# Attention softmax denominators: folded row sums split into two F32R parts, with the value matmuls and bank evacuation reordered around job boundaries

A Trainium2 kernel in Tile, reviewed for correctness before it was run.

## The reference

~~~python
import jax
import jax.numpy as jnp
from jax import lax
import numpy as np
D_MODEL = 1024
BATCH = 1
SEQ = 2048
DEPTH = 1
DEC_BATCH = 1
DEC_SEQ = 512
PAST_LEN = 128
GRID_W = 64
Q_BLOCK = 128
ROPE_THETA = 10000.0
EPS = 1e-6
A_HEADS = 8
A_KV_HEADS = 2
A_HEAD_DIM = 64
A_WIDTH = A_HEADS * A_HEAD_DIM
B_HEADS = 8
B_NOPE = 64
B_ROPE = 32
B_V = 64
B_Q_RANK = 384
B_KV_RANK = 256
B_WIDTH = B_HEADS * B_V
IN_SIZES = (A_HEADS * A_HEAD_DIM, A_KV_HEADS * A_HEAD_DIM, A_KV_HEADS * A_HEAD_DIM, A_WIDTH,
            B_Q_RANK, B_KV_RANK, B_ROPE, B_WIDTH, D_MODEL, D_MODEL)
IN_WIDTH = sum(IN_SIZES)
kernel_name = 'hybrid_gqa_mla_encoder'
def _split_points():
    pts, acc = [], 0
    for s in IN_SIZES[:-1]:
        acc += s
        pts.append(acc)
    return pts
def rms_norm(x, g):
    xf = x.astype(jnp.float32)
    y = xf * lax.rsqrt(jnp.mean(xf * xf, axis=-1, keepdims=True) + EPS)
    return (y * g.astype(jnp.float32)).astype(x.dtype)
def axial_rope_tables(n, d_rot):
    rows = n // GRID_W
    row_ids = jnp.repeat(jnp.arange(rows, dtype=jnp.float32), GRID_W)
    col_ids = jnp.tile(jnp.arange(GRID_W, dtype=jnp.float32), rows)
    d_axis = d_rot // 2
    inv = ROPE_THETA ** (-jnp.arange(0, d_axis, 2, dtype=jnp.float32) / d_axis)
    ang = jnp.concatenate([row_ids[:, None] * inv, col_ids[:, None] * inv], axis=-1)
    return jnp.cos(ang), jnp.sin(ang)
def apply_rope(x, cos, sin):
    half = x.shape[-1] // 2
    xf = x.astype(jnp.float32)
    x1, x2 = xf[..., :half], xf[..., half:]
    c = cos[None, :, None, :]
    s = sin[None, :, None, :]
    return jnp.concatenate([x1 * c - x2 * s, x2 * c + x1 * s], axis=-1).astype(x.dtype)
def block_attention(q, k, v, scale):
    bsz, n, h, dk = q.shape
    g = k.shape[2]
    r = h // g
    nb = n // Q_BLOCK
    qb = q.reshape(bsz, nb, Q_BLOCK, g, r, dk).transpose(1, 0, 2, 3, 4, 5)
    def one_block(qblk):
        s = jnp.einsum('bqgrd,bkgd->bgrqk', qblk, k, preferred_element_type=jnp.float32) * scale
        p = jax.nn.softmax(s, axis=-1).astype(v.dtype)
        return jnp.einsum('bgrqk,bkgd->bqgrd', p, v)
    o = lax.map(one_block, qb)
    return o.transpose(1, 0, 2, 3, 4, 5).reshape(bsz, n, h, v.shape[-1])
def encoder_layer(x, c, cos_a, sin_a, cos_b, sin_b, ada_w, ada_b, pre_g, post_g, w_in,
                  a_q_g, a_k_g, b_q_g, b_q_up, b_kv_g, b_kv_up, a_out, b_out, w_o):
    bsz, n, _ = x.shape
    mod = jax.nn.silu(c) @ ada_w + ada_b
    shift, scale, gate = jnp.split(mod[:, None, :], 3, axis=-1)
    h = rms_norm(x, pre_g) * (1.0 + scale) + shift
    aq, ak, av, ag, bq, bkv, bkr, bg, ma, mb = jnp.split(h @ w_in, _split_points(), axis=-1)
    qa = apply_rope(rms_norm(aq.reshape(bsz, n, A_HEADS, A_HEAD_DIM), a_q_g), cos_a, sin_a)
    ka = apply_rope(rms_norm(ak.reshape(bsz, n, A_KV_HEADS, A_HEAD_DIM), a_k_g), cos_a, sin_a)
    va = av.reshape(bsz, n, A_KV_HEADS, A_HEAD_DIM)
    ya = block_attention(qa, ka, va, A_HEAD_DIM ** -0.5).reshape(bsz, n, A_WIDTH) * jax.nn.silu(ag)
    qb = (rms_norm(bq, b_q_g) @ b_q_up).reshape(bsz, n, B_HEADS, B_NOPE + B_ROPE)
    qb = jnp.concatenate([qb[..., :B_NOPE], apply_rope(qb[..., B_NOPE:], cos_b, sin_b)], axis=-1)
    kv = (rms_norm(bkv, b_kv_g) @ b_kv_up).reshape(bsz, n, B_HEADS, B_NOPE + B_V)
    kr = apply_rope(bkr.reshape(bsz, n, 1, B_ROPE), cos_b, sin_b)
    kb = jnp.concatenate([kv[..., :B_NOPE], jnp.broadcast_to(kr, (bsz, n, B_HEADS, B_ROPE))], axis=-1)
    vb = kv[..., B_NOPE:]
    yb = block_attention(qb, kb, vb, (B_NOPE + B_ROPE) ** -0.5).reshape(bsz, n, B_WIDTH) * jax.nn.silu(bg)
    merged = jax.nn.sigmoid(ma) * (ya @ a_out) + jax.nn.sigmoid(mb) * (yb @ b_out)
    return x + gate * rms_norm(merged @ w_o, post_g)
def trunk(x, c, ada_w, ada_b, pre_norm_g, post_norm_g, w_in, a_q_norm_g, a_k_norm_g,
          b_q_norm_g, b_q_up, b_kv_norm_g, b_kv_up, a_out, b_out, w_o):
    n = x.shape[1]
    cos_a, sin_a = axial_rope_tables(n, A_HEAD_DIM)
    cos_b, sin_b = axial_rope_tables(n, B_ROPE)
    for l in range(DEPTH):
        x = encoder_layer(x, c, cos_a, sin_a, cos_b, sin_b, ada_w[l], ada_b[l], pre_norm_g[l],
                          post_norm_g[l], w_in[l], a_q_norm_g[l], a_k_norm_g[l], b_q_norm_g[l],
                          b_q_up[l], b_kv_norm_g[l], b_kv_up[l], a_out[l], b_out[l], w_o[l])
    return x
def setup_inputs(seed: int = 0) -> dict:
    key = jax.random.key(seed)
    ks = jax.random.split(key, 20)
    f32 = jnp.float32
    def nrm(k, shape, s):
        return jax.random.normal(k, shape, f32) * s
    def gain(k, d):
        return 1.0 + 0.02 * jax.random.normal(k, (DEPTH, d), f32)
    return {
        'x_prompt': jax.random.normal(ks[0], (BATCH, SEQ, D_MODEL), f32),
        'x_sample': jax.random.normal(ks[1], (DEC_BATCH, DEC_SEQ, D_MODEL), f32),
        'c_prompt': jax.random.normal(ks[2], (BATCH, D_MODEL), f32),
        'c_sample': jax.random.normal(ks[3], (DEC_BATCH, D_MODEL), f32),
        'ada_w': nrm(ks[4], (DEPTH, D_MODEL, 3 * D_MODEL), 0.2 * D_MODEL ** -0.5),
        'ada_b': nrm(ks[5], (DEPTH, 3 * D_MODEL), 0.02),
        'pre_norm_g': gain(ks[6], D_MODEL),
        'post_norm_g': gain(ks[7], D_MODEL),
        'w_in': nrm(ks[8], (DEPTH, D_MODEL, IN_WIDTH), D_MODEL ** -0.5),
        'a_q_norm_g': gain(ks[9], A_HEAD_DIM),
        'a_k_norm_g': gain(ks[10], A_HEAD_DIM),
        'b_q_norm_g': gain(ks[11], B_Q_RANK),
        'b_q_up': nrm(ks[12], (DEPTH, B_Q_RANK, B_HEADS * (B_NOPE + B_ROPE)), B_Q_RANK ** -0.5),
        'b_kv_norm_g': gain(ks[13], B_KV_RANK),
        'b_kv_up': nrm(ks[14], (DEPTH, B_KV_RANK, B_HEADS * (B_NOPE + B_V)), B_KV_RANK ** -0.5),
        'a_out': nrm(ks[15], (DEPTH, A_WIDTH, D_MODEL), A_WIDTH ** -0.5),
        'b_out': nrm(ks[16], (DEPTH, B_WIDTH, D_MODEL), B_WIDTH ** -0.5),
        'w_o': nrm(ks[17], (DEPTH, D_MODEL, D_MODEL), D_MODEL ** -0.5),
    }
def reference(x_prompt, x_sample, c_prompt, c_sample, ada_w, ada_b, pre_norm_g, post_norm_g,
              w_in, a_q_norm_g, a_k_norm_g, b_q_norm_g, b_q_up, b_kv_norm_g, b_kv_up,
              a_out, b_out, w_o):
    y_prompt = trunk(x_prompt, c_prompt, ada_w, ada_b, pre_norm_g, post_norm_g, w_in,
                     a_q_norm_g, a_k_norm_g, b_q_norm_g, b_q_up, b_kv_norm_g, b_kv_up,
                     a_out, b_out, w_o)
    y_sample = trunk(x_sample, c_sample, ada_w, ada_b, pre_norm_g, post_norm_g, w_in,
                     a_q_norm_g, a_k_norm_g, b_q_norm_g, b_q_up, b_kv_norm_g, b_kv_up,
                     a_out, b_out, w_o)
    return (y_prompt, y_sample)
_drawn_inputs = setup_inputs
def setup_inputs(seed=0):
    import zlib
    import numpy as np
    out = dict(_drawn_inputs(seed))
    spreads = {}
    factors = {'pre_norm_g': 8.0,
     'post_norm_g': 8.0,
     'a_q_norm_g': 8.0,
     'a_k_norm_g': 8.0,
     'b_q_norm_g': 8.0,
     'b_kv_norm_g': 8.0}
    for name, (base, spread) in spreads.items():
        noise = np.random.default_rng([zlib.crc32(name.encode()), seed]).standard_normal(out[name].shape)
        drawn = base * np.exp(spread * noise) if base else spread * noise
        out[name] = jnp.asarray(drawn.astype(out[name].dtype))
    for name, factor in factors.items():
        out[name] = (out[name] * factor).astype(out[name].dtype)
    return out
~~~

## The kernel before

This version passed the check below.

Parts that the change does not touch are left out, as marked.

~~~python
import contextlib
import numpy as np
import concourse.bass as bass
import concourse.tile as tile
from concourse import mybir
from concourse.masks import make_identity
F32 = mybir.dt.float32
F32R = mybir.dt.float32r
AF = mybir.ActivationFunctionType
ALU = mybir.AluOpType
AX = mybir.AxisListType
PSUM = bass.MemoryType.PSUM
DRAM = bass.MemoryType.DRAM
P = 128
D = 1024
KD = D // P
NP_TOK = 2048
NS_TOK = 512
NTOK = NP_TOK + NS_TOK
CH = 512
NCH = NTOK // CH
EPS = 1e-6
SC_A = 64 ** -0.5
SC_B = 96 ** -0.5
C_AQ, C_AG, C_BQ, C_BKV, C_BG = 0, 768, 1280, 1664, 1952
def emit(tc, x_prompt, x_sample, c_prompt, c_sample, ada_w, ada_b, pre_g, post_g, w_in,
# ... lines 27 to 48 left out
    def rstd(pool, ss, n, width):
        r = pool.tile([P, width], F32, tag="rs", name=nm("rs"), bufs=4)
        nc.gpsimd.tensor_scalar(out=r, in0=ss, scalar1=1.0 / n, scalar2=EPS, op0=ALU.mult, op1=ALU.add)
        r2 = pool.tile([P, width], F32, tag="rs2", name=nm("rs2"), bufs=4)
        nc.gpsimd.tensor_tensor(out=r2, in0=r, in1=mhalf[:, 0:width], op=ALU.pow)
        return r2
    def rope(pool, ps3, cc, ss, H, d, r, out3):
        hf = d // 2
        t1 = pool.tile([P, H, d], F32, tag="rp1", name=nm("rp1"), bufs=2)
        t2 = pool.tile([P, H, d], F32, tag="rp2", name=nm("rp2"), bufs=2)
# ... lines 59 to 68 left out
    dram_cm = tc.tile_pool(name="dram", bufs=1, space=DRAM)
    const_cm = tc.tile_pool(name="const", bufs=1)
    with dram_cm as dram, const_cm as const:
        def dt(name, *shape):
            return dram.tile(list(shape), F32, name=name)
# ... lines 74 to 89 left out
        ident = const.tile([P, P], F32, name="ident")
        make_identity(nc, ident)
        mhalf = const.tile([P, 8], F32, name="mhalf")
        nc.gpsimd.memset(mhalf, -0.5)
        av = const.tile([P, 8, 2], F32, name="av")
        bv = const.tile([P, 8, 2], F32, name="bv")
# ... lines 96 to 99 left out
class Pool:
    def __init__(self, tc, name, side="left", space=None):
        kw = {"side": side} if space is None else {"space": space}
        self.cm = tc.tile_pool(name=name, bufs=1, reuse_waits="tile", **kw)
        self.pool = self.cm.__enter__()
    def tile(self, *a, **k):
        return self.pool.tile(*a, **k)
    def close(self):
        self.cm.__exit__(None, None, None)
UP_LAG = 8
UP_FILL = 96
STEP_FILL = 12
PART = 4
LEAD = 4
BACK = 2
VW = 130
# ... lines 116 to 118 left out
def in_proj(tc, nc, env):
# ... lines 120 to 127 left out
    def mm_bank():
        return pp.tile([P, CH], F32, tag="mm", name=nm("mm"), bufs=5)
    def tr_bank():
        return pp.tile([P, CH], F32, tag="tr", name=nm("tr"), bufs=3)
    xt = {}
    xbufs, tbufs = [7], [2]
    vec = ip.tile([56, P], F32, name="vec")
# ... lines 135 to 141 left out
    vecT = ip.tile([P, 56], F32, name="vecT")
    nc.vector.tensor_copy(out=vecT, in_=vps[:, 0:56])
    cs = ip.tile([P, 16], F32, name="cs")
# ... lines 145 to 149 left out
    csr = ip.tile([P, 8, 4], F32R, name="csr")
    split(csv, csr[:, :, 0:2], csr[:, :, 2:4])
    comb = ip.tile([4, 2], F32, name="comb")
# ... lines 153 to 159 left out
    def half_w(c0, n, kh, eng=nc.gpsimd):
        raw = ip.tile([P, 4, 384], F32, tag="wraw", name=nm("wraw"), bufs=2)
        dma(raw[:, :, 0:n], e.w_in[0, kh * 512:(kh + 1) * 512, c0:c0 + n].rearrange("(k p) n -> p k n", p=P))
        h = ip.tile([P, 4, 384], F32R, tag="wh", name=nm("wh"), bufs=4)
        l = ip.tile([P, 4, 384], F32R, tag="wl", name=nm("wl"), bufs=4)
# ... lines 165 to 169 left out
    def load_xt(c, tt):
        t = xp[0].tile([P, D], F32, tag="x", name=nm("x"), bufs=xbufs[0])
        dma(t, e.x_rows(c * CH + tt * P, P))
        xt.setdefault(c, []).append(t)
    def ada_load(f):
        w = ada.tile([P, KD, 2, P], F32, tag="raw", name=nm("wada"), bufs=4)
# ... lines 176 to 179 left out
    gq = ip.tile([P, 64], F32, name="gq")
    gk = ip.tile([P, 64], F32, name="gk")
    gbq = ip.tile([P, 384], F32, name="gbq")
    gbk = ip.tile([P, 256], F32, name="gbk")
# ... lines 184 to 199 left out
    b1 = ip.tile([P, 8], F32, name="b1")
    nc.vector.tensor_scalar(out=b1, in0=vecT[:, 40:48], scalar1=1.0, scalar2=None, op0=ALU.add)
    def modulate(f):
        ps = tr_bank()
        w = ada_w[f]
        h, l = (ada.tile([P, KD, 2, P], F32R, tag=t, name=nm("ada"), bufs=2) for t in "hl")
# ... lines 206 to 210 left out
        row = ada.tile([4, 256], F32, tag="row", name=nm("row"), bufs=2)
# ... lines 212 to 219 left out
    def stat(c):
        for tt in range(len(xt.get(c, ())), 4):
            load_xt(c, tt)
        for t in xt[c]:
            ss = ip.tile([P, 2], F32, tag="ss2", name=nm("ss2"), bufs=4)
            for hf in range(2):
                junk = ip.tile([P, CH], F32, tag="junk", name=nm("junk"), bufs=1)
# ... lines 227 to 231 left out
    def prep_steps(c, first):
# ... lines 233 to 235 left out
        hh = pool.tile([P, KD, CH], F32R, tag="hh", name=nm("hh"), bufs=1)
        hl = pool.tile([P, KD, CH], F32R, tag="hl", name=nm("hl"), bufs=1)
# ... lines 238 to 254 left out
    def make_table(c):
        ta = sp[0].tile([P, 4, P], F32, tag="ta", name=nm("ta"), bufs=1)
        dma(ta, e.tab_a[tok0(c):tok0(c) + CH, :].rearrange("(t p) d -> p t d", p=P))
        tb = sp[0].tile([P, 4, 256], F32, tag="tab", name=nm("tb"), bufs=tbufs[0])
# ... lines 259 to 282 left out
    def heads_stat(ps, H):
        sq = sp[0].tile([P, 384], F32, tag="sq", name=nm("sq"), bufs=2)
        nc.scalar.activation(out=sq[:, 0:H * 64], in_=ps[:, 0:H * 64], func=AF.Square)
        ss = sp[0].tile([P, 8], F32, tag="ss8", name=nm("ss8"), bufs=2)
# ... lines 287 to 289 left out
    def rot_tile():
        return sp[0].tile([P, 384], F32, tag="rot", name=nm("rot"), bufs=5)
    def to_fm(tiles, c0, m, dst):
# ... lines 293 to 295 left out
        h = sp[0].tile([P, CH], F32R, tag="oh", name=nm("oh"), bufs=2)
        l = sp[0].tile([P, CH], F32R, tag="ol", name=nm("ol"), bufs=2)
# ... lines 298 to 316 left out
    def proc_a2(w, c):
        tb = tab.pop(c)
        tiles = []
        for tt in range(4):
# ... lines 321 to 327 left out
            v = sp[0].tile([P, 2, 2, 64], F32R, tag="va", name=nm("va"), bufs=2)
# ... lines 329 to 334 left out
    def lat_norm(ps, n, gain, out):
        sq = sp[0].tile([P, 384], F32, tag="sq", name=nm("sq"), bufs=2)
        ss = sp[0].tile([P, 1], F32, tag="ss1", name=nm("ss1"), bufs=4)
# ... lines 338 to 349 left out
    def proc_b2(w, c):
        tb = sp[0].tile([P, 4, 64], F32, tag="tbb", name=nm("tbb"), bufs=tbufs[0])
# ... lines 352 to 363 left out
    def gate_group(c0, n):
        def proc(w, c):
            for f in range(n // P):
# ... lines 367 to 369 left out
                g = ip.tile([P, CH], F32, tag="gt", name=nm("gt"), bufs=2)
# ... lines 371 to 377 left out
    def gate_vec():
        mps = [mm_bank() for _ in range(2)]
        for k in range(KD):
            w, h, l = (xp[0].tile([P, D], t, tag="x", name=nm("wada"), bufs=7) for t in (F32, F32R, F32R))
# ... lines 382 to 386 left out
        row = xp[0].tile([P, D], F32, tag="x", name=nm("mrow"), bufs=7)[0:4, :]
# ... lines 388 to 392 left out
        gpf = ip.tile([P, 2, 8], F32, name="gpf")
# ... lines 394 to 398 left out
        gpr = ip.tile([16, P], F32, name="gpr")
# ... lines 400 to 425 left out
    for n, (si, kind, g) in enumerate(todo):
# ... lines 427 to 468 left out
        if kind == "tm" and (n + 1 == len(todo) or todo[n + 1][1:] == ("gate", gate_groups[0])):
# ... lines 470 to 472 left out
            if si < len(sets) - 1:
# ... lines 474 to 478 left out
                tiles = 0
        if n == len(todo) - 2:
            cur = [mm_bank]
            filler = late_gates(nc, e, fl, lambda: cur[0](), hts[4])
            next(filler)
    ip.close()
    up = Pool(tc, "up", "right")
    def rest(middle):
        with tc.manual_schedule(engines={mybir.EngineType.SP, mybir.EngineType.PE}):
            ups = up_proj(tc, nc, e, up, mm_bank, sets[-1], upws, lk)
# ... lines 489 to 491 left out
            done = UP_FILL
            for n, _ in enumerate(ups):
                if n in (3, 9, 15):
                    middle[0].pop(0)()
                for _ in range(STEP_FILL):
                    next(filler)
                    done += 1
            while done % (3 * KD):
                next(filler)
                done += 1
# ... lines 502 to 504 left out
        return done
    return ha, fl, filler, cur, rest
def gate_dst(e, col):
    if col < C_BG:
        return e.g_s[0][(col - C_AG) // P], True
    if col < C_BG + 512:
        return e.g_s[1][(col - C_BG) // P], True
    j = (col - C_BG - 512) // P
    return e.m_s[j // 8][j % 8], False
def gate_mm(nc, ps, ht, w):
    hh, hl = ht
    i = 0
    for k in range(KD):
        wh, wl = w(k)
        for lt, rt in ((wh, hh), (wh, hl), (wl, hh)):
            nc.tensor.matmul(ps, lhsT=lt, rhs=rt[:, k, :], start=(i == 0), stop=(i == 23))
            i += 1
            yield True
def late_gates(nc, e, fl, bank, ht):
    c = NCH - 1
    cols = [C_AG + i * P for i in range(4)] + [C_BG + i * P for i in range(20)]
    def load(col):
        raws = []
        for kh in range(2):
            raw = fl.tile([P, 4, P], F32, tag="raw", name=e.nm("raw"), bufs=2)
# ... lines 530 to 532 left out
    def tiles():
        return [fl.tile([P, KD, P], F32R, tag=s, name=e.nm("f" + s), bufs=2) for s in "hl"]
    def part(raws, hl, kh):
        h, l = (t[:, 4 * kh:4 * kh + 4, :] for t in hl)
        nc.scalar.copy(out=h, in_=raws[kh])
        nc.gpsimd.tensor_tensor(out=l, in0=raws[kh], in1=e.f32(h), op=ALU.subtract)
    ws = []
    for col in cols[:2]:
# ... lines 541 to 544 left out
    raws = load(cols[2])
    yield True
    for i, col in enumerate(cols):
        h, l = ws.pop(0)
        ps = bank()
        for n, _ in enumerate(gate_mm(nc, ps, ht, lambda k: (h[:, k, :], l[:, k, :]))):
            if i and i + 1 < len(cols):
                if n == 0:
                    ws.append(tiles())
                if n in (PART, PART + 6):
                    part(raws, ws[-1], int(n > PART))
                if n == PART + 10 and i + 2 < len(cols):
                    raws = load(cols[i + 2])
            if n == 23:
                g = fl.tile([P, CH], F32, tag="g", name=e.nm("fg"), bufs=1)
                nc.scalar.copy(out=g, in_=ps)
                e.dma(gate_dst(e, col)[0][:, c * CH:(c + 1) * CH], g)
            yield True
def up_weights(nc, e, pool, raws):
    out = []
    for name, nk, n in (("wqn", 3, CH), ("wqr", 3, 256), ("wkn", 2, CH), ("wkv", 2, CH)):
        out.append([pool.tile([P, nk, n], F32R, name=e.nm(f"{name}{s}")) for s in "hl"])
    wq_n, wq_r, wk_n, wk_v = out
    n = 0
    for src, nk, width, parts in ((e.b_kv_up, 2, 128, ((wk_n, 0, 64), (wk_v, 64, 128))),
                                  (e.b_q_up, 3, 96, ((wq_n, 0, 64), (wq_r, 64, 96)))):
        for k in range(nk):
            rp, tag = raws[n % len(raws)]
            n += 1
            raw = rp.tile([P, 8 * width], F32, tag=tag, name=e.nm("uraw"), bufs=1)
            e.dma(raw, src[0, k * P:(k + 1) * P, :])
            rv = raw.rearrange("p (h e) -> p h e", e=width)
            for dst, a, b in parts:
                d0, d1 = (t[:, k, :].rearrange("p (h d) -> p h d", h=8) for t in dst)
                e.split(rv[:, :, a:b], d0, d1)
    return out
def up_latents(nc, e, pool, tag, src, nk, c):
    t = [pool.tile([P, nk, CH], F32R, tag=f"{tag}{s}", name=e.nm("lat"), bufs=1) for s in "hl"]
# ... lines 583 to 585 left out
def up_proj(tc, nc, e, up, bank, chunks, weights, early=None):
    dma, nm, split, rope, f32 = e.dma, e.nm, e.split, e.rope, e.f32
    wq_n, wq_r, wk_n, wk_v = weights
    def mm3(ps, nk, st, mv):
        i = 0
        for k in range(nk):
            for a, b in ((0, 0), (0, 1), (1, 0)):
                nc.tensor.matmul(ps, lhsT=st(a, k), rhs=mv(b, k), start=(i == 0), stop=(i == 3 * nk - 1))
                i += 1
    def out_fm(ps, dst):
        h = up.tile([P, CH], F32R, tag="uh", name=nm("uh"), bufs=2)
        l = up.tile([P, CH], F32R, tag="ul", name=nm("ul"), bufs=2)
# ... lines 598 to 600 left out
    for c in chunks:
        sl = slice(c * CH, (c + 1) * CH)
        lk = early or up_latents(nc, e, up, "lat", e.lk_s, 2, c)
        if early:
            lq = up_latents(nc, e, up, "lat", e.lq_s, 3, c)
        if c == chunks[0]:
            yield True
        for hp in range(4):
            fs = slice(hp * P, (hp + 1) * P)
            ps = bank()
            mm3(ps, 2, lambda a, k: wk_n[a][:, k, fs], lambda b, k: lk[b][:, k, :])
            out_fm(ps, [s[hp, :, sl] for s in e.bkn_s])
            yield True
        for tt in range(4):
            ts = slice(tt * P, (tt + 1) * P)
            ps = bank()
            mm3(ps, 2, lambda a, k: lk[a][:, k, ts], lambda b, k: wk_v[b][:, k, :])
            v = up.tile([P, 8, 2, 64], F32R, tag="uv", name=nm("uv"), bufs=1)
            split(ps.rearrange("p (h d) -> p h d", d=64), v[:, :, 1, :], v[:, :, 0, :])
            a = c * CH + tt * P
            dma(e.vb_s[a:a + P], f32(v).rearrange("p h s d -> p h (s d)"))
            yield True
        if not early:
            lq = up_latents(nc, e, up, "lat", e.lq_s, 3, c)
            yield True
        for hp in range(4):
            fs = slice(hp * P, (hp + 1) * P)
            ps = bank()
            mm3(ps, 3, lambda a, k: wq_n[a][:, k, fs], lambda b, k: lq[b][:, k, :])
            out_fm(ps, [s[hp, :, sl] for s in e.bqn_s])
            yield True
        tb = up.tile([P, 4, 64], F32, tag="utb", name=nm("utb"), bufs=1)
        t0 = (c % 4) * CH
        dma(tb, e.tab_b[t0:t0 + CH, :].rearrange("(t p) d -> p t d", p=P))
        rts = []
        for tt in range(4):
# ... lines 637 to 639 left out
            rt = up.tile([P, 256], F32, tag="urt", name=nm("urt"), bufs=4)
            rope(up, ps[:, 0:256].rearrange("p (h d) -> p h d", d=32), tb[:, tt, 0:32], tb[:, tt, 32:64],
                 8, 32, None, rt.rearrange("p (h d) -> p h d", d=32))
            rts.append(rt)
            yield True
        for q in range(2):
            ps = bank()
            for tt in range(4):
                nc.tensor.transpose(out=ps[:, tt * P:(tt + 1) * P], in_=rts[tt][:, q * P:(q + 1) * P],
                                    identity=e.ident)
            out_fm(ps, [s[q * P:(q + 1) * P, sl] for s in e.bqr_s])
            yield True
class Job:
    pass
def attention(tc, nc, env, h4):
    e = NS(env)
    dma, nm, f32 = e.dma, e.nm, e.f32
    ha, fl, filler, cur, rest = h4
    kp = Pool(tc, "kp", "left")
    kv = [[], []]
    def kv_tiles(pool, n, tag):
        k1, k2 = (pool.tile([P, n], F32R, name=f"k{s}{tag}") for s in (1, 2))
        vt = pool.tile([P, n // P, VW], F32R, name=f"vt{tag}")
        nc.vector.memset(f32(k2[64:128, :]), 0.0)
        nc.vector.memset(f32(k2[64:65, :]), -1.0)
        nc.vector.memset(f32(vt[:, :, P:VW]), 1.0)
        return k1, k2, vt
    for i in range(2):
        kv[0].append(kv_tiles(kp, NP_TOK, i))
    k3s = []
    for n in (NP_TOK, NS_TOK):
        k3 = kp.tile([P, n], F32R, name=f"k3{n}")
        nc.gpsimd.memset(f32(k3), 0.0)
        nc.gpsimd.memset(f32(k3[64:65, :]), -1.0)
        k3s.append(k3)
    qzs = []
    def zero_q(pool):
        qz = pool.tile([P, CH], F32R, name=nm("qz"))
        nc.vector.memset(f32(qz), 0.0)
        qzs.append(qz)
    zero_q(kp)
    zero_q(kp)
    sel = [kp.tile([P, VW - 64], t, name=f"sel{n}") for n, t in enumerate((F32, F32R))]
    for a in (sel[0], f32(sel[1])):
        nc.vector.memset(a, 0.0)
        nc.vector.memset(a[:, 64:VW - 64], 1.0)
    tops = [[kp.tile([P, 32], F32, name=f"m{s}{n}") for s in "pt"] for n in range(3)]
    for m, _ in tops:
        nc.vector.memset(m, 0.0)
    kcur = {"n": [0, 0]}
    def load_k(br, kvh, smp, post):
        key = (br, kvh, smp)
        if key in kcur:
            return
        t0, n = (NP_TOK, NS_TOK) if smp else (0, NP_TOK)
        sl = slice(t0, t0 + n)
        k1, k2, vt = kv[smp][kcur["n"][smp] % len(kv[smp])]
        kcur["n"][smp] += 1
        rows = slice(64 * (kvh % 2), 64 * (kvh % 2) + 64)
        if br == 0:
# ... lines 700 to 711 left out
        for t in range(0, n // P, 4):
            post(vt[:, t:t + 4, 0:P], vsrc[:, t:t + 4, :])
        if br == 1 and ("k3", smp) not in kcur:
            post(k3s[smp][0:32, :], e.kr_s[0][:, sl])
            kcur["k3", smp] = True
        kcur[key] = (k1, k2, vt)
    def kv_of(br, h):
        return br, h // 4 if br == 0 else h
# ... lines 720 to 723 left out
        rows = slice(64 * (h % 2), 64 * (h % 2) + 64)
        return [s[h // 2, rows, sl] for s in (e.aq_s if br == 0 else e.bqn_s)], \
            [s[32 * h:32 * h + 32, sl] for s in e.bqr_s]
    def start(i, br, h, c):
        j = Job()
        j.br, j.h, j.c = br, h, c
        j.last = (br, h, c) == specs[-1]
        smp = int(c == 4)
        j.nk = (NS_TOK if smp else NP_TOK) // P
        j.direct = 0 if smp else j.nk // 2 - 1
        j.k1, j.k2, j.vt = kcur[(*kv_of(br, h), smp)]
        j.k3 = k3s[smp]
        qn, qr = q_src(br, h, c)
        j.qz = qzs[i % 3]
        j.qm = kp.tile([P, CH], F32R, tag="qm", name=nm("qm"), bufs=4)
        if br == 0:
            dma(f32(j.qm), qn[0].partition_broadcast(2))
            j.km = j.k1
            j.scale = SC_A
# ... lines 743 to 747 left out
        j.mx = kp.tile([P, 4, 2], F32, tag="mx", name=nm("mx"), bufs=3)
        return j
    specs = [(br, h, c) for br in range(2) for h in range(8) for c in range(5)]
    pairs = [(NS_TOK if sp[2] == 4 else NP_TOK) // (2 * P) for sp in specs]
    started = {}
    def first():
# ... lines 754 to 758 left out
    firsts = first()
    filled = rest(firsts)
    at = Pool(tc, "at", "left")
    pp = Pool(tc, "at_ps", space=PSUM)
    def mp_bank():
        return pp.tile([P, 2, CH], F32, tag="mp", name=nm("mp"), bufs=1)
    def x_bank():
        return pp.tile([P, CH], F32, tag="X", name=nm("pv"), bufs=1)
    def y_bank():
        return pp.tile([P, CH], F32, tag="Y", name=nm("py"), bufs=1)
    f_banks = [x_bank, y_bank]
    def f_bank():
        f_banks.append(f_banks.pop(0))
        return f_banks[-1]()
    cur[0] = f_bank
    wt = None
    zero_q(at)
    kv[1].append(kv_tiles(at, NS_TOK, "s"))
    def start_main(i, br, h, c):
        qn, qr = q_src(br, h, c)
# ... lines 779 to 782 left out
        q1 = at.tile([P, CH], F32R, tag="q1", name=nm("q1"), bufs=3)
# ... lines 784 to 786 left out
        return lambda j, ks: ((j.k2[:, ks], j.qm), (j.k1[:, ks], q1), (j.k3[:, ks], qz))
    jobs = []
    clock = [0]
    queue = []
    def later(steps, f):
        queue.append((clock[0] + steps, len(jobs), f))
        queue.sort(key=lambda q: q[0])
    def due(last=False):
        while queue and (last or queue[0][0] <= clock[0]):
            queue.pop(0)[2]()
    def ahead(i):
        started[i] = start(i, *specs[i])
    def max_stream():
        for i, sp in enumerate(specs):
            j = started.pop(i, None) or start(i, *sp)
            jobs.append(j)
            long = j.nk > 4
            for n in range(pairs[i]):
                if n == 3 and i + 1 < len(specs):
                    ahead(i + 1)
                if n == 6 and i + 2 < len(specs) and pairs[i + 1] < 8:
                    ahead(i + 2)
                mp = mp_bank()
                for a in range(2):
                    qt, kc = (n // 2, 2 * (n % 2) + a) if long else (2 * n + a, 0)
                    nc.tensor.matmul(mp[:, a, :], lhsT=j.qm[:, qt * P:(qt + 1) * P],
                                     rhs=j.km[:, kc * CH:(kc + 1) * CH], start=True, stop=True)
                if long:
                    nc.vector.tensor_reduce(out=j.mx[:, n // 2, n % 2:n % 2 + 1], in_=mp.rearrange("p a k -> p (a k)"),
# ... lines 816 to 818 left out
                if n + 1 < pairs[i]:
                    yield True
            m, mt = tops[i % 3]
            if long:
                nc.vector.tensor_reduce(out=m[:, 0:4], in_=j.mx, axis=AX.X, op=ALU.max)
            nc.vector.transpose(out=mt, in_=m)
            def row(j=j, mt=mt):
                r = f32(j.qz[64:65, :]).rearrange("o (t b q) -> o t b q", b=4, q=32)
                for b in range(4):
                    dma(r[:, :, b, :], mt[32 * b:32 * b + 4, :])
            later(1, row)
            yield True
    def scores(j, n):
        if n == 0:
            if j.direct:
                j.acc = at.tile([P, 2, CH], F32, tag="acc", name=nm("acc"), bufs=2)
            j.hs, j.ls = [], []
        st = pp.tile([P, 2, CH], F32, tag="st", name=nm("st"), bufs=2)
        for a in range(2):
            kt = 2 * n + a
            ps = j.passes(j, slice(kt * P, (kt + 1) * P))
            for i, (k, q) in enumerate(ps):
                nc.tensor.matmul(st[:, a, :], lhsT=k, rhs=q, start=(i == 0), stop=(i == len(ps) - 1))
        h = at.tile([P, 2, CH], F32R, tag="ph", name=nm("ph"), bufs=6)
        j.hs.append(h)
        nc.scalar.activation(out=h, in_=st, func=AF.Exp, scale=j.scale)
        nc.scalar.activation(out=st, in_=st, func=AF.Exp, scale=j.scale)
        if 0 < n < j.direct:
            nc.gpsimd.tensor_tensor(out=j.acc, in0=f32(j.hs[0]) if n == 1 else j.acc, in1=f32(h), op=ALU.add)
            if n == j.direct - 1:
                nc.gpsimd.tensor_tensor(out=j.acc[:, 0, :], in0=j.acc[:, 0, :], in1=j.acc[:, 1, :], op=ALU.add)
        return st
    def lows(j, st):
        l = at.tile([P, 2, CH], F32R, tag="pl", name=nm("pl"), bufs=4)
        nc.vector.tensor_tensor(out=l, in0=st, in1=f32(j.hs[-1]), op=ALU.subtract)
        j.ls.append(l)
    def values(j, kt):
        if kt == 0:
            j.X, j.Y = x_bank(), y_bank()
        n, a = kt // 2, kt % 2
        y = j.Y[0:VW - 64, :]
        st, sp = kt == 0, kt == j.nk - 1
        nc.tensor.matmul(j.X, lhsT=j.vt[:, kt, 0:P], rhs=j.hs[n][:, a, :], start=st, stop=sp)
        nc.tensor.matmul(y, lhsT=j.vt[:, kt, 64:VW], rhs=j.ls[n][:, a, :], start=st, stop=False)
        if n >= j.direct:
            nc.tensor.matmul(y, lhsT=sel[1], rhs=j.hs[n][:, a, :], start=False, stop=sp and not j.direct)
        if sp and j.direct:
            nc.tensor.matmul(y, lhsT=sel[0], rhs=j.acc[:, 0, :], start=False, stop=True)
        return j if sp else None
    def finish(j):
        y = at.tile([VW - 64, CH], F32, tag="y", name=nm("ys"), bufs=2)
        xa = at.tile([P, CH], F32, tag="xa", name=nm("xa"), bufs=2)
        nc.scalar.copy(out=xa, in_=j.X)
        nc.scalar.copy(out=y, in_=j.Y[0:VW - 64, :])
        later(1, lambda: dma(e.sums[j.br][j.c, j.h:j.h + 1, :], y[64:65, :]))
        if j.h == 7 and not j.last:
            for k, step in enumerate(inverse(nc, e, at, j.br, j.c)):
                later(6 + 2 * k, step)
        if (j.br, j.h, j.c) == (1, 7, 0):
            for k, step in enumerate(tail_load(nc, e, wt, 1, 0, first_y)):
                later(13 + 3 * k, step)
        def rest():
            s = at.tile([64, CH], F32, tag="s", name=nm("s"), bufs=2)
            nc.gpsimd.tensor_tensor(out=xa[0:64, :], in0=xa[0:64, :], in1=y[0:64, :], op=ALU.add)
            later(1, lambda: dma(s, xa[64:128, :]))
            later(3, lambda: nc.gpsimd.tensor_tensor(out=s, in0=s, in1=xa[0:64, :], op=ALU.add))
            later(5, lambda: dma(
                e.o_s[j.br][j.h // 2, 64 * (j.h % 2):64 * (j.h % 2) + 64, j.c * CH:(j.c + 1) * CH], s))
        return rest
    stream = max_stream()
    done = [0]
    def advance(to):
        while done[0] < to and next(stream, None) is not None:
            done[0] += 1
    steps = [(i, n) for i, m in enumerate(pairs) for n in range(m)]
    lead = pairs[0] + LEAD
    left = 24 * KD * 3 - filled
    wa, first_y, y0 = [], [], []
    with contextlib.ExitStack() as order:
# ... lines 898 to 900 left out
        for t in range(lead):
            advance(t + 1)
            if firsts[1]:
                firsts[1].pop(0)()
            due(True)
            while used * lead < left * (t + 1):
                next(filler, None)
                used += 1
        for _ in filler:
            pass
        fl.close()
        ha.close()
        wt = Pool(tc, "wt", "right")
        passes = {0: start_main(0, *specs[0])}
        order.close()
        order.enter_context(tc.manual_schedule(engines={eng.PE, eng.Activation, eng.DVE, eng.Pool, eng.SP}))
        ready, g = [], -1
        while g + 1 < len(steps) or ready:
            g += 1
            clock[0] = g
            st, rest = None, None
            if g < len(steps):
                i, n = steps[g]
                br, h, c = specs[i]
                if c < 2 and n == 4:
                    late = [0]
                    def post_later(out, in_):
                        later(late[0], lambda: post_now(out, in_))
                        late[0] += 1
                    if c == 0 and i + 5 < len(specs):
                        load_k(*kv_of(*specs[i + 5][0:2]), 0, post_later)
                    if c == 1:
                        load_k(*kv_of(br, h), 1, post_later)
                if n == 0:
                    for k in range(i + 1, min(i + 3, len(specs))):
                        if k not in passes and (k == i + 1 or pairs[i + 1] < 8):
                            passes[k] = start_main(k, *specs[k])
                    jobs[i].passes = passes.pop(i)
                    if specs[i] == (1, 0, 0):
                        for k in range(4):
                            later(24 * k + 4, lambda k=k: wa.append(load_raw(nc, e, wt, e.a_out, k)))
                            later(24 * k + 12, lambda k=k: wa.append(
                                split_raw(nc, e, wt, "wa", wa.pop(), k, nc.gpsimd)))
                        for m, step in enumerate(tail_load(nc, e, wt, 0, 0, first_y)):
                            later(24 * m + 100, step)
                        for k in range(4):
                            later(180 + 2 * k, lambda k=k: split_y(nc, e, wt, 0, first_y[0], k, y0))
                st = scores(jobs[i], n)
                ready += [(g + BACK + (n == 0), jobs[i], 2 * n + a) for a in range(2)]
            now = sum(r[0] <= g for r in ready)
            for m in range(min(now, 3)):
                if m == 1:
                    advance(lead + g + 1)
                _, j, kt = ready.pop(0)
                if values(j, kt):
                    rest = finish(j)
            if now < 2:
                advance(lead + g + 1)
            due()
            if st is not None:
                lows(jobs[i], st)
            if rest:
                rest()
        due(True)
        pp.close()
        tp = Pool(tc, "tl_ps", space=PSUM)
        ab0 = [out_proj(nc, e, tp, dp, wa, y0) for dp in range(1)]
        ab0 += [out_proj(nc, e, tp, dp, wa, y0) for dp in range(1, 4)]
    at.close()
    kp.close()
    return wt, wa, tp, y0, ab0, first_y[-1]
def inverse(nc, e, pool, br, c):
    rr = pool.tile([P, 32], F32, tag="rr", name=e.nm("rr"), bufs=2)
    def load():
        e.dma(rr, e.sums[br][c].rearrange("h (i q) -> (h i) q", q=32))
    def invert():
        nc.vector.reciprocal(out=rr, in_=rr)
# ... lines 978 to 980 left out
def load_raw(nc, e, wt, src, k, tag="raw"):
    raw = wt.tile([P, D], F32, tag=tag, name=e.nm("raw"), bufs=2 if tag == "raw" else 1)
    e.dma(raw, src[0, k * P:(k + 1) * P, :])
    return raw
def split_raw(nc, e, pool, name, raw, k, eng):
    h, l = (pool.tile([P, D], F32R, name=f"{name}{s}{k}") for s in "hl")
    nc.scalar.copy(out=h, in_=raw)
    eng.tensor_tensor(out=l, in0=raw, in1=e.f32(h), op=ALU.subtract)
    return h, l
T = 256
def tail_load(nc, e, wt, br, t0, out):
    sl = slice(t0, t0 + T)
    t = []
    def loads():
        o = wt.tile([P, 4, T], F32, tag="o", name=e.nm("o"), bufs=1)
        gt = wt.tile([P, 4, T], F32, tag="g", name=e.nm("g"), bufs=1)
        rt = wt.tile([P, 4, T], F32, tag="rt", name=e.nm("rt"), bufs=1)
# ... lines 998 to 1004 left out
    def norm():
        o, gt, rt = t
        nc.gpsimd.tensor_tensor(out=o, in0=o, in1=rt, op=ALU.mult)
    def gate():
        o, gt, rt = t
        if t0 >= NP_TOK:
            sg = wt.tile([P, 4, T], F32, tag="rt", name=e.nm("sg"), bufs=1)
            nc.scalar.activation(out=sg, in_=gt, func=AF.Sigmoid)
            nc.vector.tensor_tensor(out=gt, in0=gt, in1=sg, op=ALU.mult)
        nc.gpsimd.tensor_tensor(out=o, in0=o, in1=gt, op=ALU.mult)
        out.append(o)
    return loads, norm, gate
def split_y(nc, e, pool, br, o, part=None, out=None):
    out = [] if out is None else out
    if not out:
        out += [pool.tile([P, 4, T], F32R, tag=f"y{s}{br}", name=e.nm("y"), bufs=1) for s in "hl"]
    h, l = out
    for k in range(4) if part is None else (part,):
        e.split(o[:, k, :], h[:, k, :], l[:, k, :])
    return h, l
def out_proj(nc, e, pp, dp, w, y):
    ps = pp.tile([P, 2, T], F32, tag="ab", name=e.nm("ab"), bufs=4)
    for dd in range(2):
        cols = slice((2 * dp + dd) * P, (2 * dp + dd + 1) * P)
        i = 0
        for k in range(4):
            wh, wl = (a[:, cols] for a in w[k])
            yh, yl = (a[:, k, :] for a in y)
            for a, b in ((wh, yh), (wh, yl), (wl, yh)):
                nc.tensor.matmul(ps[:, dd, :], lhsT=a, rhs=b, start=(i == 0), stop=(i == 11))
                i += 1
    return ps
def tail(tc, nc, env, state):
# ... lines 1038 to 1040 left out
    with tc.tile_pool(name="tl", bufs=1, side="left", reuse_waits="tile") as tl:
        wb, wo = [], []
        gp = None
        for t0 in range(0, NTOK, T):
            sl = slice(t0, t0 + T)
            if t0 in (0, NP_TOK):
                gp = tl.tile([P, D], F32, tag="gp", name=nm("gp"), bufs=1)
                g = 0 if t0 == 0 else 1
                dma(gp, e.gp_s[8 * g:8 * g + 8, :].rearrange("f p -> (f p)").partition_broadcast(P))
            if t0 == 0:
                y1 = split_y(nc, e, tl, 1, o1)
                raws = [load_raw(nc, e, wt, e.b_out, k, tag) for k, tag in enumerate(("raw", "raw", "g", "rt"))]
                for src, w, name, n in ((e.b_out, wb, "wb", 4), (e.w_o, wo, "wo", KD)):
                    for k in range(n):
                        raw = raws.pop(0) if raws else load_raw(nc, e, wt, src, k)
                        w.append(split_raw(nc, e, tl, name, raw, k, nc.vector if k % 2 else nc.gpsimd))
            y = [y0, y1]
            if t0 == T:
                for step in inverse(nc, e, tl, 1, NCH - 1):
                    step()
            mh = tl.tile([P, KD, T], F32R, tag="mh", name=nm("mh"), bufs=1)
            ml = tl.tile([P, KD, T], F32R, tag="ml", name=nm("ml"), bufs=1)
            m0 = tl.tile([P, KD, T], F32, tag="m0", name=nm("m0"), bufs=1)
            for br, dp in [(br, dp) for br in range(2) for dp in range(KD // 2)]:
                ds = slice(2 * dp, 2 * dp + 2)
                mt = tl.tile([P, 2, T], F32, tag="mt", name=nm("mt"), bufs=3)
                dma(mt, e.m_s[br][ds, :, sl].rearrange("d p t -> p d t"))
                if t0 >= NP_TOK:
                    nc.scalar.activation(out=mt, in_=mt, func=AF.Sigmoid)
                ps = ab0.pop(0) if ab0 else out_proj(nc, e, pp, dp, (wa, wb)[br], y[br])
                if br == 0:
                    nc.vector.tensor_tensor(out=m0[:, ds, :], in0=ps, in1=mt, op=ALU.mult)
                else:
                    nc.vector.tensor_tensor(out=mt, in0=ps, in1=mt, op=ALU.mult)
                    nc.gpsimd.tensor_tensor(out=mt, in0=mt, in1=m0[:, ds, :], op=ALU.add)
                    split(mt, mh[:, ds, :], ml[:, ds, :])
                if dp == KD // 2 - 1 and t0 + T < NTOK:
                    nxt = []
                    for step in tail_load(nc, e, wt, br, t0 + T, nxt):
# ... lines 1080 to 1084 left out
            for tt in range(T // P):
                xt = wt.tile([P, D], F32, tag="raw", name=nm("x"), bufs=2)
                dma(xt, e.x_rows(t0 + tt * P, P))
                ts = slice(tt * P, (tt + 1) * P)
                ss = tl.tile([P, 2], F32, tag="ss", name=nm("ss"), bufs=2)
                zs = []
                for hf in range(2):
                    fs = slice(hf * CH, (hf + 1) * CH)
                    z = pp.tile([P, CH], F32, tag="z", name=nm("z"), bufs=4)
                    i = 0
                    for k in range(KD):
                        for a, b in ((mh, 0), (mh, 1), (ml, 0)):
                            nc.tensor.matmul(z, lhsT=a[:, k, ts], rhs=wo[k][b][:, fs], start=(i == 0), stop=(i == 23))
                            i += 1
                    junk = tl.tile([P, CH], F32, tag="t", name=nm("junk"), bufs=2)
                    nc.scalar.activation(out=junk, in_=z, func=AF.Square, accum_out=ss[:, hf:hf + 1])
                    zs.append(z)
                sm = tl.tile([P, 1], F32, tag="sm", name=nm("sm"), bufs=2)
                nc.gpsimd.tensor_tensor(out=sm, in0=ss[:, 0:1], in1=ss[:, 1:2], op=ALU.add)
                r = e.rstd(tl, sm, D, 1)
                for hf in range(2):
                    fs = slice(hf * CH, (hf + 1) * CH)
                    t = tl.tile([P, CH], F32, tag="t", name=nm("t"), bufs=2)
                    nc.vector.scalar_tensor_tensor(out=t, in0=zs[hf], scalar=r, in1=gp[:, fs], op0=ALU.mult, op1=ALU.mult)
                    eng = nc.vector if hf else nc.gpsimd
                    eng.tensor_tensor(out=xt[:, fs], in0=xt[:, fs], in1=t, op=ALU.add)
                    if t0 + T == NTOK:
# ... lines 1112 to 1116 left out
_INS = ['x_prompt', 'x_sample', 'c_prompt', 'c_sample', 'ada_w', 'ada_b', 'pre_norm_g', 'post_norm_g', 'w_in',
        'a_q_norm_g', 'a_k_norm_g', 'b_q_norm_g', 'b_q_up', 'b_kv_norm_g', 'b_kv_up', 'a_out', 'b_out', 'w_o']
_OUTS = [((1, NP_TOK, D), 'float32'), ((1, NS_TOK, D), 'float32')]
def rope_table(n, d):
# ... lines 1121 to 1125 left out
    inv = inv.astype(np.float32)
    ang = np.concatenate([row[:, None] * inv, col[:, None] * inv], axis=-1)
    c, s = np.cos(ang), np.sin(ang)
    return np.ascontiguousarray(np.concatenate([c, c, -s, s], axis=-1).astype(np.float32))
def kernel(**inputs):
    import concourse.bacc as bacc
    from concourse.bass_utils import run_bass_kernel_spmd
    nc = bacc.Bacc("TRN2", target_bir_lowering=False, num_devices=1)
    arrays, args = {}, []
    for name in _INS:
        a = np.ascontiguousarray(inputs[name])
        arrays[f"in_{name}"] = a
        args.append(nc.dram_tensor(f"in_{name}", a.shape, mybir.dt.from_np(a.dtype), kind="ExternalInput").ap())
    for name, d in (("tab_a", 64), ("tab_b", 32)):
        a = rope_table(NP_TOK, d)
        arrays[name] = a
        args.append(nc.dram_tensor(name, a.shape, mybir.dt.from_np(a.dtype), kind="ExternalInput").ap())
    for i, (shape, dtype) in enumerate(_OUTS):
        args.append(nc.dram_tensor(f"out_{i}", shape, mybir.dt.from_np(np.dtype(dtype)), kind="ExternalOutput").ap())
    with tile.TileContext(nc, schedule_with_timeline_sim=True) as tc:
        emit(tc, *args)
    r = run_bass_kernel_spmd(nc, [arrays], core_ids=[0])
    return tuple(r.results[0][f"out_{i}"] for i in range(len(_OUTS)))
~~~

## The change

The folded sum of exponentials in `j.acc` used to reach the Y bank through one full F32 matmul against `sel[0]`. The change splits that sum into a rounded F32R part and an F32R remainder, and adds both through the single F32R `sel`, so no F32 matmul remains on this path. The value step is divided into `values_x` and `values_y`, and the evacuation into `finish` and `finish_sums`. For branch 0 the sum matmuls move one step past the job's last value, and the next job opens X before Y so the tensor engine does not wait for the Y copy.

~~~diff
--- before.py
+++ after.py
@@ -678,12 +678,11 @@
         nc.vector.memset(f32(qz), 0.0)
         qzs.append(qz)
     zero_q(kp)
     zero_q(kp)
-    sel = [kp.tile([P, VW - 64], t, name=f"sel{n}") for n, t in enumerate((F32, F32R))]
-    for a in (sel[0], f32(sel[1])):
-        nc.vector.memset(a, 0.0)
-        nc.vector.memset(a[:, 64:VW - 64], 1.0)
+    sel = kp.tile([P, VW - 64], F32R, name="sel")
+    nc.vector.memset(f32(sel), 0.0)
+    nc.vector.memset(f32(sel[:, 64:VW - 64]), 1.0)
     tops = [[kp.tile([P, 32], F32, name=f"m{s}{n}") for s in "pt"] for n in range(3)]
     for m, _ in tops:
         nc.vector.memset(m, 0.0)
     kcur = {"n": [0, 0]}
@@ -729,8 +728,9 @@
         j.br, j.h, j.c = br, h, c
         j.last = (br, h, c) == specs[-1]
         smp = int(c == 4)
         j.nk = (NS_TOK if smp else NP_TOK) // P
+        j.parts = not smp
         j.direct = 0 if smp else j.nk // 2 - 1
         j.k1, j.k2, j.vt = kcur[(*kv_of(br, h), smp)]
         j.k3 = k3s[smp]
         qn, qr = q_src(br, h, c)
@@ -827,9 +827,9 @@
                 for b in range(4):
                     dma(r[:, :, b, :], mt[32 * b:32 * b + 4, :])
             later(1, row)
             yield True
-    def scores(j, n):
+    def scores(j, n, ended):
         if n == 0:
             if j.direct:
                 j.acc = at.tile([P, 2, CH], F32, tag="acc", name=nm("acc"), bufs=2)
             j.hs, j.ls = [], []
@@ -841,35 +841,50 @@
                 nc.tensor.matmul(st[:, a, :], lhsT=k, rhs=q, start=(i == 0), stop=(i == len(ps) - 1))
         h = at.tile([P, 2, CH], F32R, tag="ph", name=nm("ph"), bufs=6)
         j.hs.append(h)
         nc.scalar.activation(out=h, in_=st, func=AF.Exp, scale=j.scale)
+        if ended:
+            sum_parts(ended)
         nc.scalar.activation(out=st, in_=st, func=AF.Exp, scale=j.scale)
         if 0 < n < j.direct:
             nc.gpsimd.tensor_tensor(out=j.acc, in0=f32(j.hs[0]) if n == 1 else j.acc, in1=f32(h), op=ALU.add)
             if n == j.direct - 1:
                 nc.gpsimd.tensor_tensor(out=j.acc[:, 0, :], in0=j.acc[:, 0, :], in1=j.acc[:, 1, :], op=ALU.add)
         return st
+    def sum_parts(j):
+        a = j.acc[:, 0, :]
+        j.sum = at.tile([P, 2, CH], F32R, tag="ph", name=nm("hl"), bufs=6)
+        nc.scalar.copy(out=j.sum[:, 0, :], in_=a)
+        nc.gpsimd.tensor_tensor(out=j.sum[:, 1, :], in0=a, in1=f32(j.sum[:, 0, :]), op=ALU.subtract)
     def lows(j, st):
         l = at.tile([P, 2, CH], F32R, tag="pl", name=nm("pl"), bufs=4)
         nc.vector.tensor_tensor(out=l, in0=st, in1=f32(j.hs[-1]), op=ALU.subtract)
         j.ls.append(l)
-    def values(j, kt):
+    def values_x(j, kt):
         if kt == 0:
-            j.X, j.Y = x_bank(), y_bank()
+            j.X = x_bank()
+        nc.tensor.matmul(j.X, lhsT=j.vt[:, kt, 0:P], rhs=j.hs[kt // 2][:, kt % 2, :], start=kt == 0, stop=kt == j.nk - 1)
+    def values_y(j, kt):
+        if kt == 0:
+            j.Y = y_bank()
         n, a = kt // 2, kt % 2
         y = j.Y[0:VW - 64, :]
-        st, sp = kt == 0, kt == j.nk - 1
-        nc.tensor.matmul(j.X, lhsT=j.vt[:, kt, 0:P], rhs=j.hs[n][:, a, :], start=st, stop=sp)
-        nc.tensor.matmul(y, lhsT=j.vt[:, kt, 64:VW], rhs=j.ls[n][:, a, :], start=st, stop=False)
+        sp = kt == j.nk - 1
+        nc.tensor.matmul(y, lhsT=j.vt[:, kt, 64:VW], rhs=j.ls[n][:, a, :], start=kt == 0, stop=False)
         if n >= j.direct:
-            nc.tensor.matmul(y, lhsT=sel[1], rhs=j.hs[n][:, a, :], start=False, stop=sp and not j.direct)
-        if sp and j.direct:
-            nc.tensor.matmul(y, lhsT=sel[0], rhs=j.acc[:, 0, :], start=False, stop=True)
-        return j if sp else None
+            nc.tensor.matmul(y, lhsT=sel, rhs=j.hs[n][:, a, :], start=False, stop=sp and not j.direct)
+        if sp and j.parts and j.br:
+            sums(j)
+        return sp
+    def sums(j):
+        for k in range(2):
+            nc.tensor.matmul(j.Y[0:VW - 64, :], lhsT=sel, rhs=j.sum[:, k, :], start=False, stop=k == 1)
     def finish(j):
+        j.xa = at.tile([P, CH], F32, tag="xa", name=nm("xa"), bufs=2)
+        nc.scalar.copy(out=j.xa, in_=j.X)
+    def finish_sums(j):
+        xa = j.xa
         y = at.tile([VW - 64, CH], F32, tag="y", name=nm("ys"), bufs=2)
-        xa = at.tile([P, CH], F32, tag="xa", name=nm("xa"), bufs=2)
-        nc.scalar.copy(out=xa, in_=j.X)
         nc.scalar.copy(out=y, in_=j.Y[0:VW - 64, :])
         later(1, lambda: dma(e.sums[j.br][j.c, j.h:j.h + 1, :], y[64:65, :]))
         if j.h == 7 and not j.last:
             for k, step in enumerate(inverse(nc, e, at, j.br, j.c)):
@@ -913,10 +928,10 @@
         wt = Pool(tc, "wt", "right")
         passes = {0: start_main(0, *specs[0])}
         order.close()
         order.enter_context(tc.manual_schedule(engines={eng.PE, eng.Activation, eng.DVE, eng.Pool, eng.SP}))
-        ready, g = [], -1
-        while g + 1 < len(steps) or ready:
+        ready, ending, g = [], [], -1
+        while g + 1 < len(steps) or ready or ending:
             g += 1
             clock[0] = g
             st, rest = None, None
             if g < len(steps):
@@ -944,19 +959,37 @@
                         for m, step in enumerate(tail_load(nc, e, wt, 0, 0, first_y)):
                             later(24 * m + 100, step)
                         for k in range(4):
                             later(180 + 2 * k, lambda k=k: split_y(nc, e, wt, 0, first_y[0], k, y0))
-                st = scores(jobs[i], n)
+                st = scores(jobs[i], n, jobs[i - 1] if i and jobs[i - 1].parts and n == 1 - jobs[i - 1].br else None)
                 ready += [(g + BACK + (n == 0), jobs[i], 2 * n + a) for a in range(2)]
             now = sum(r[0] <= g for r in ready)
-            for m in range(min(now, 3)):
+            todo, ready = ready[:min(now, 3)], ready[min(now, 3):]
+            late = now > 2 and todo[0][1].br == 0 and todo[0][2] == 0
+            for m, (_, j, kt) in enumerate(todo):
+                if late and m == 1:
+                    values_x(j, kt)
                 if m == 1:
                     advance(lead + g + 1)
-                _, j, kt = ready.pop(0)
-                if values(j, kt):
-                    rest = finish(j)
+                if late and m == 1:
+                    values_y(*todo[0][1:])
+                    values_y(j, kt)
+                    continue
+                values_x(j, kt)
+                if late and m == 0:
+                    continue
+                if values_y(j, kt):
+                    finish(j)
+                    if j.parts and not j.br:
+                        ending.append((g + 1, j))
+                    else:
+                        rest = finish_sums(j)
             if now < 2:
                 advance(lead + g + 1)
+            if ending and ending[0][0] == g:
+                j = ending.pop(0)[1]
+                sums(j)
+                rest = finish_sums(j)
             due()
             if st is not None:
                 lows(jobs[i], st)
             if rest:
~~~

## The check

The check is the build for the chip, then a run in the instruction-level simulator with its race detector on. The run must end, and the outputs must be finite and agree with the reference within bounds. The ways it can end:

A. it passes
B. a data race: two accesses to the same memory (SBUF, PSUM or DRAM) that nothing orders, a PSUM bank conflict among them
C. a semaphore race: a wait that different increments can meet, or an increment or clear that is not ordered with a wait and can change what the wait sees
D. deadlock or hang: instructions wait on each other for ever, whether the build finds the cycle, the simulator stops, or the run times out
E. NaN or inf turns up in an output or on the way
F. wrong values: finite, but they differ from the reference by more than the check allows
G. a read of memory that was never written or still holds another tile's data, or an access out of bounds
H. the build refuses the kernel: no space, an operand or instruction that the hardware rules do not allow, or a check of the builder such as low-precision accumulation
I. the chip stops the program with an error

## The review, before the run

Call the first step of the job after a long one step 0. Long jobs have 8 pairs and `direct` = 7; sample jobs have 2 pairs and `direct` = 0.

**Order of the value steps.** `ready` gets `g + BACK + (n == 0)`. The old job's kt 14 and 15 therefore run at step 1, nothing is ready at step 2, and four entries are ready at step 3. Three run at step 3 and three at step 4, after which there is no backlog. After a sample job, its kt 0–2 run at step 3, kt 3 at step 4, and the next job opens at step 5. The entries stay in ready order, so slicing `todo` equals the old `pop(0)`.

**Y bank (`bufs=1`), least trusted.**
- Branch 0: kt 15 leaves the group open at step 1. `ending` holds g+1, so `sums(j)` and the ACT copy come at step 2. The next `y_bank()` is first written at step 3.
- Branch 1: `sums` runs inside `values_y` at step 1.
- `start` is set only at kt 0. The late path issues Y for kt 0 before kt 1 and 2. Nothing else starts a group in that bank while a job's group is open, so no written-bits are cleared under an open group, the hazard described in the Trainium skill's "PSUM — Partial Sum Buffer".
- Sample jobs still stop on their last `sel` matmul, since `sp and not j.direct` is true.

**X bank.** Copied by `finish` at step 1 and reopened at step 3 or later. Safe.

**`j.sum` exists before use.** The `ended` condition `n == 1 - jobs[i - 1].br` fires at step 1 for branch 0, with use at step 2. It fires at step 0 for branch 1, with use at step 1. Every long job has a successor of at least two pairs, and the final spec is a sample job. `acc` was folded at n = 6, step −2; its slot is not needed until two long jobs later.

**`ph` slots (6), now with one extra tile per long job.** For branch 0 the sequence is h(−3), h(−2), h(−1), h(0), h(1), S, h(2), and so on.
- h(2) replaces h(−3), read at step −1. h(4) replaces h(−1), read at step 1.
- h(5), h(6) and h(7) replace S, read at step 2, h(0), read at step 3, and h(1), read at step 4.
- Branch 1 and the sample case shift by at most one place.

Every old reader precedes the new writer in program order, so no cycle forms. Pool's write of `j.sum[:, 1, :]` reads the ACT half, so it also follows the slot's release.

**Other buffers.** `pl` reads stay in the same steps. `xa` is last read at step 5 and reused at step 11 at the earliest. `y` and `s` have similar room. Every PSUM bank count is unchanged and SBUF use falls by one `sel` tile.

**The name `late`.** It is a list in the preload block and a boolean later in the same loop. `post_later` evaluates `late[0]` while `load_k` runs, right after `late = [0]`. The deferred lambda uses only `out` and `in_`. The visible `post` calls in `load_k` are immediate.

**`rest`.** At step 2 no values are ready, so the assignment from `ending` overwrites nothing. The loop condition includes `ending`.

**DRAM.** The `sums` row is stored one step after `finish_sums`; `inverse` starts six steps after it. The order is kept.

**Dtypes and layout.** `sel` is [128, 66], with ones in columns 64–65, and the output is `Y[0:66]`. The memset through an f32 view and the F32R writes by ACT and Pool all have precedents in the passing version. Pool touches only SBUF here.

**Numerics.** The rounded part plus its rounded remainder carries `acc` almost to fp32, and multiplying by 1.0 is exact. Pairs 0–6 come from `acc` and pair 7 from the direct matmul, so nothing is counted twice or missed.

**Ignored return.** The late branch drops `values_y`'s result for kt 0 and 1, and neither is last for nk of 4 or 16.

Chances: A 93%, B 1%, C 0.5%, D 2%, E 0.5%, F 1%, G 0.5%, H 1%, I 0.5%.

Forecast: A.

## The result

The version passed the check. It also gave the right result on a Trainium2 chip.

## Why

No run with a part left out is shown. The explanation comes from counting steps in the code, and it agrees with the pass in the simulator and on the chip. Below, step 0 is the first step of the job that follows a long one.

**The Y bank, one slot, with an accumulation left open over a step.** `ready += [(g + BACK + (n == 0), jobs[i], 2 * n + a) for a in range(2)]` puts kt 14 and 15 of the long job at step 1. Nothing falls due at step 2, and kt 0–3 of the next job fall due at step 3. In branch 0, `ending.append((g + 1, j))` places `sums(j)` and the copy in `finish_sums` at step 2, inside that gap. The next job's first Y matmul therefore comes after them in code order.

Had the entry said `g + 2`, kt 0's Y matmul would stand inside step 3's `todo` loop, and `sums(j)` would follow that loop. PE would wait at that matmul for the only Y slot, which is held by a tile whose remaining writes come later on PE itself. That is a cycle (not run).

**Accumulation flags.** In `sums`, `start=False, stop=k == 1` continues the group that kt 0 opened. `sel` spans all 66 output rows and has zeros in its first 64 columns. On a chip, a start flag on the first of these matmuls would overwrite the low-part values in rows 0–63 with zeros and drop pair 7 and the low parts from the sums (not run).

**Existence of `j.sum`.** `n == 1 - jobs[i - 1].br` fires at step 1 after a branch-0 job, for a use at step 2. It fires at step 0 after a branch-1 job, for a use at step 1. Sample jobs have only n = 0 and n = 1, so both cases fit. A test for n = 2 would never fire after a c = 3 job, and `sums` would find no `j.sum` (not run).

**The `ph` ring.** The split adds one tile per long job to six slots. In branch 0, h(4) takes the slot of h(−1), last read at step 1. Then h(5), h(6) and h(7) take the slots of the split tile, read at step 2, h(0), read at step 3, and h(1), read at step 4. Each writer stands after the old tile's last reader. Pool's remainder reads `f32(j.sum[:, 0, :])`, so it follows the ACT copy.

**X before Y at the opening.** At step 3 the branch-0 order is X for kt 0, X for kt 1, `advance`, Y for kt 0, Y for kt 1, then X and Y for kt 2. Each matmul is issued once because of the two `continue` lines. Without the one after `values_y(j, kt)`, kt 1 would be added twice to both banks, giving wrong values (not run).

**Numerics.** `acc` holds pairs 0–6, and the direct `sel` matmul adds pair 7 under `n >= j.direct`. The rounded half plus the remainder restores `acc` almost fully, and every non-zero weight in `sel` is 1.0.

The evidence does not settle how much margin each place has, whether the reordering saves time, or what the omitted lines of `load_k` do beyond the visible `post` calls. The `or ending` in the loop condition does not decide anything here: the last spec is a branch-1 sample job, which never enters `ending`.

## On a chip

A simulator pass leaves open the exact rounding of F32R matmuls on the array, about which nothing was shown, and how the real written-bits act on an output of 66 rows. The Trainium skill's "PSUM — Partial Sum Buffer" says those bits go by 32-partition quadrant, so this output touches the bits of partitions 0–95; by the code nothing else uses the Y bank while its group is open. The chip run gave the right result, which supports both points for this kernel.

## The review in hindsight

The forecast of A was right. The deciding step was the count under "Order of the value steps": kt 14 and 15 at step 1, "nothing is ready at step 2, and four entries are ready at step 3". That empty step is what lets one Y slot carry a group whose last two matmuls come late, and it also shows that assigning `rest` from `ending` overwrites nothing.

The slot-by-slot count of `ph` closed the second risk with numbers, including the extra tile. The check of `late`, used both as a list and as a boolean in one loop, was rightly closed by when `post_later` evaluates `late[0]`, and was limited to the visible calls.

One point was credited with more than it does: "The loop condition includes `ending`" is true, but with these specs `ending` is already empty when the steps run out. This does not affect the forecast.

## What to carry to other kernels

When the end of an accumulation is moved past a job boundary, write out step by step when the old group's last matmul, its copy and the next group's first matmul are issued; with one PSUM slot and one engine in code order, the old group's matmuls must all come first. When an extra tile joins a shared tag, recount the ring with it included, and compare each new writer's step with the old tile's last reader. Check that a trigger tied to the next job's step number also fires for the shortest job.
